# A change to a kernel

A Trainium2 kernel in raw Bass. Each change is traced through the code before it is run; then its result is given, and at the end why.

## The inputs

From the reference program:

~~~python
D_MODEL = 1024
BATCH = 1
SEQ = 512
DEPTH = 2
NSA_HEADS = 8
NSA_GROUPS = 2
NSA_HPG = NSA_HEADS // NSA_GROUPS
NSA_DK = 64
NSA_DV = 64
CMP_BLOCK = 32
CMP_STRIDE = 16
SLC_BLOCK = 64
N_SELECT = 16
WINDOW = 512
MLA_HEADS = 8
MLA_NOPE = 64
MLA_ROPE = 32
MLA_V = 64
MLA_Q_RANK = 384
MLA_KV_RANK = 256
ROPE_THETA = 10000.0
D_FF = 2816
N_MOD = 9
Q_BLOCK = 128
NORM_EPS = 1e-6
IN_SPLITS = (
    NSA_HEADS * NSA_DK,
    NSA_GROUPS * NSA_DK,
    NSA_GROUPS * NSA_DV,
    NSA_GROUPS * NSA_DK,
    NSA_GROUPS * NSA_DV,
    NSA_GROUPS * NSA_DK,
    NSA_GROUPS * NSA_DV,
    3 * NSA_HEADS,
    MLA_Q_RANK,
    MLA_KV_RANK,
    MLA_ROPE,
    2 * D_MODEL,
)
IN_TOTAL = sum(IN_SPLITS)
DEPTH_2 = 1
N_BRANCH = 4
BRANCH_WIDTH = 512
ML_HEADS = 4
ML_DK = 128
ML_DV = 128
FX_HEADS = 4
FX_DH = 128
LRU_WIDTH = 512
LRU_BLOCKS = 8
LRU_BLOCK = 64
CONV_WIDTH = 4
LRU_C = 8.0
GLA_HEADS = 4
GLA_DK = 64
GLA_DV = 128
GLA_RANK = 16
GLA_TAU = 16.0
D_FF_2 = 4 * D_MODEL
CHUNK = 64
def setup_inputs(seed=0):
    out = dict(first_inputs(seed))
    for name, value in second_inputs(seed + 1).items():
        if name != "x":
            out[name + "_2"] = value
    return out
def setup_inputs(seed=0):
    import zlib
    import numpy as np
    out = dict(_drawn_inputs(seed))
    spreads = {}
    factors = {'mla_q_norm': 8.0, 'mla_kv_norm': 3.878, 'fx_qnorm_g_2': 2.933, 'fx_knorm_g_2': 2.751}
    for name, (base, spread) in spreads.items():
        noise = np.random.default_rng([zlib.crc32(name.encode()), seed]).standard_normal(out[name].shape)
        drawn = base * np.exp(spread * noise) if base else spread * noise
        out[name] = __import__('jax').numpy.asarray(drawn.astype(out[name].dtype))
    for name, factor in factors.items():
        out[name] = (out[name] * factor).astype(out[name].dtype)
    return out
~~~

## The kernel

This version passes the check below. Parts that the changes do not touch are left out, as marked.

~~~python
S = 512
DM = 1024
FF1 = 22
FF2 = 32
NRAW = 8
NW = 3
AHEAD = 2
CHUNK_FF = 11
# ... lines 9 to 18 stand in the diff
                fm(g, 8, j)
                if u:
                    fm(u, 8, j)
# ... lines 22 to 34 stand in the diff
            t.append((f"inT{l}", k0, n, 0, 280, True))
        for x in "kv":
            for c in range(4):
                t.append((f"c1{x}{l}", 0, 1, c * 1024, 1024, False))
        t.append((f"c2{l}", 0, 1, 0, 256, False))
# ... lines 40 to 46 left out
        t.append((f"uv{l}", 0, 2, 0, 512, True))
        for m in range(8):
            fm(f"gA{l}", 8, m)
            fm(f"wa{l}", 4, m)
            fm(f"gB{l}", 8, m)
# ... lines 52 to 58 stand in the diff
            t.append((name, k0, 2, 0, 512, True))
    def merge(n):
        for m in range(8):
            fm("zg", 8, 8 * n + m)
            fm(f"br{n}", 4, m)
# ... lines 64 to 82 left out
    ffn("up2", None, "dn2", FF2)
    return t
def columns():
    at, n = {}, 0
    for name, w in ([("c", 8)]
                    + [(f"{x}{l}", w) for l in range(2) for x, w in
                       (("bada", 72), ("qn", 3), ("kvn", 2), ("pek", 32), ("pev", 32))]
# ... lines 90 to 96 stand in the diff
def program(nc, A, OUT, stop=None):
    import concourse.bass as bass
    from concourse import mybir
    from contextlib import ExitStack
    F32, F32R = mybir.dt.float32, mybir.dt.float32r
    ALU, ACT, AX = mybir.AluOpType, mybir.ActivationFunctionType, mybir.AxisListType
    MUL, ADD, SUB, MAX, MIN = ALU.mult, ALU.add, ALU.subtract, ALU.max, ALU.min
    V, SC, PO, TE = nc.vector, nc.scalar, nc.gpsimd, nc.tensor
    top = ExitStack()
    names = [0]
    def sem(name):
        return top.enter_context(nc.semaphore(name))
    class Queue:
        def __init__(self, name):
            self.sem, self.n, self.ops, self.seen = sem("s_" + name), 0, [], {}
        def __call__(self, waits, f, *args, inc=True, **named):
            need = {}
            for s, v in waits:
# ... lines 115 to 121 left out
        def last(self):
            return (self.sem, self.n)
        def run(self, eng):
            for waits, f, args, named, inc in self.ops:
                for s, v in waits:
# ... lines 127 to 131 left out
        def dma(self, waits, s, dst, src):
            self(waits, lambda: nc.sync.dma_start(dst, src).then_inc(s, 16), inc=False)
    pe, act, dve, pool, sp = (Queue(x) for x in ("pe", "act", "dve", "pool", "sp"))
    def barrier():
        toks = [q.last() for q in (pe, act, dve, pool)]
        for q in (pe, act, dve, pool):
            q([t for t in toks if t[0] is not q.sem], None, inc=False)
    def sb(ctx, shape, dt=F32):
        names[0] += 1
        return ctx.enter_context(nc.sbuf_tensor(f"t{names[0]}", shape, dt))
    class Slot:
        def __init__(self, ap):
            self.ap, self.free, self.held = ap, [], False
        def done(self, *toks):
            self.free, self.held = list(toks), False
    class Ring:
        def __init__(self, slots):
            self.slots, self.i = slots, 0
        def take(self):
            s = self.slots[self.i % len(self.slots)]
            assert not s.held, "a buffer is taken before its release"
            self.i += 1
            s.held = True
            return s
    banks = [Slot(top.enter_context(nc.psum_tensor(f"ps{i}", [128, 512], F32))) for i in range(8)]
    B8 = Ring(banks)
    cols, ncol = columns()
    cst = sb(top, [128, ncol])
    x = sb(top, [128, 8, 512])
    raw = [sb(top, [128, 1024]) for _ in range(NRAW)]
    wh = [sb(top, [128, 1024], F32R) for _ in range(NW)]
    wl = [sb(top, [128, 1024], F32R) for _ in range(NW)]
    uh = sb(top, [128, 8, 512], F32R)
# ... lines 165 to 171 stand in the diff
        a, w = cols[name]
        assert i + n <= w
        return cst[:, a + i:a + i + n]
    ident = col("ident", 0, 128)
    ones = col("ones", 0, 128)
# ... lines 177 to 182 left out
    IN = (s_in, 32)
    ntab = [0]
    def table(dst, src, *waits):
        sp.dma(waits, s_tab, dst, src)
        ntab[0] += 1
        return (s_tab, 16 * ntab[0])
# ... lines 189 to 191 left out
    class Stream:
# ... lines 193 to 224 left out
        def get(self, name, k0, c0):
            i = self.next
            assert todo[i][0] == name and todo[i][1] == k0 and todo[i][3] == c0, (todo[i], name, k0, c0)
            self.next += 1
            while self.split_n <= i + AHEAD and self.split_n < self.dma_n:
                self.split()
            t = self.tiles.pop(i)
            if todo[i][5]:
                w = t.w
                t.hi = lambda k: wh[t.slot.ap][:, k * w:(k + 1) * w]
                t.lo = lambda k: wl[t.slot.ap][:, k * w:(k + 1) * w]
            return t
        def done(self, t, tok):
            if todo[t.i][5]:
                t.slot.done(tok)
            else:
                self.release_raw(t, tok)
    st = Stream()
    for _ in range(NRAW):
        st.load()
    def mm(out, lhsT, rhs, start, stop, *waits, inc=False):
        return pe([*waits], TE.matmul, out, lhsT, rhs, start=start, stop=stop, inc=inc)
    class HL:
# ... lines 248 to 253 stand in the diff
        return dst.tok[k]
    def fm(bank, name, k0, nk, c, R, first=True, last=True, r0=None):
        r0 = k0 if r0 is None else r0
        k = 0
        for a, n in chunks(nk, 8):
            t = st.get(name, k0 + a, c * 128)
            for i in range(n):
                r = r0 + a + i
                s0, s1 = first and k == 0, last and k == nk - 1
                waits = [t.tok, R.tok[r]] + (bank.free if s0 else [])
                mm(bank.ap[:, :], t.hi(i), R.h[:, r, :], s0, False, *waits)
                mm(bank.ap[:, :], t.lo(i), R.h[:, r, :], False, False)
# ... lines 266 to 271 stand in the diff
        for k0, n in chunks(nk, per):
            t = st.get(names, k0, 0)
            for b in range(4):
                for i in range(n):
# ... lines 276 to 278 left out
                    waits = [t.tok, R.tok[k]] + (bs[b].free if k == 0 else [])
                    mm(o, R.h[:, k, sl], t.hi(i), k == 0, False, *waits)
# ... lines 281 to 294 left out
        bk = B8.take()
        n = 4 * len(accs)
        for i, (ap, tok) in enumerate(accs):
# ... lines 298 to 307 left out
        bk = B8.take()
        bk.tok = mm(bk.ap[:, :], ones, dg.ap[:], True, True, a, *bk.free, inc=True)
        dg.done(bk.tok)
        return bk
    def norm(src, n, tok, div, dst, scale, shift=None, f32=None):
# ... lines 313 to 315 left out
        free = pe.last()
        for k in range(n):
# ... lines 318 to 320 left out
            if shift is not None:
                a = dve([a], V.tensor_scalar, o, t0.ap[:], scale(k), shift(k), MUL, ADD)
            else:
                a = dve([a], V.tensor_scalar, o, t0.ap[:], scale(k), None, MUL)
            if dst is not None:
                b = act([a, free], SC.activation, dst.h[:, k, :], o, ACT.Copy)
                a = dve([b, free], V.tensor_tensor, dst.l[:, k, :], o, dst.h[:, k, :].bitcast(F32), SUB)
                dst.tok[k] = a
            t0.done(a)
            if k == n - 1:
# ... lines 331 to 351 stand in the diff
        else:
# ... lines 353 to 360 stand in the diff
                free = pe.last()
                for j in range(n):
                    b1 = B8.take()
                    t1 = fm(b1, g, 0, 8, a0 + j, U)
                    s = tmp.take()
                    if u:
                        a = act([t1, *s.free], SC.activation, s.ap[:], b1.ap[:], ACT.Silu)
                        b1.done(a)
                        b2 = B8.take()
                        t2 = fm(b2, u, 0, 8, a0 + j, U)
                        a = dve([t2, a], V.tensor_tensor, s.ap[:], s.ap[:], b2.ap[:], MUL)
                        b2.done(a)
                    else:
                        a = act([t1, *s.free], SC.activation, s.ap[:], b1.ap[:], ACT.Relu)
                        b1.done(a)
                        a = dve([a], V.tensor_tensor, s.ap[:], s.ap[:], s.ap[:], MUL)
                    s.done(split_to(H, j, s.ap[:], a, free))
                for m in range(8):
# ... lines 379 to 411 stand in the diff
                t = pe([a, *bk.free], TE.transpose, bk.ap[:, 128 * b:128 * b + 128], p.ap[:, 128 * b:128 * b + 128], ident)
            p.done(t)
            pt = PT.take()
            u["pt"] = pt
            u["tp"] = act([t, *pt.free], SC.activation, pt.ap[:, 0:L], bk.ap[:, 0:L], ACT.Copy)
            bk.done(u["tp"])
        def s2(u):
            if u["open"]:
                cur[0] = OB_.take()
            bk, pt = cur[0], u["pt"]
            o = u["out"](bk.ap)
            first = True
            if u["pre"] is not None:
                lh, rh, tok = u["pre"]
                mm(o, lh, rh, True, False, tok, *bk.free)
                first = False
            nb = u["L"] // 128
            for b in range(nb):
                t = mm(o, u["v"](b), pt.ap[:, 128 * b:128 * b + 128], first and u["first"], u["end"] and b == nb - 1,
                       u["tp"], *u["waits"], *bk.free, inc=(b == nb - 1))
                first = False
            pt.done(t)
# ... lines 434 to 465 stand in the diff
                tkv = []
                for i in range(2):
                    b = B8.take()
                    t = fm(b, f"inA{l}", 0, 8, 4 + i, U)
                    for j in range(2):
                        pe_ = col(f"pe{'kv'[i]}{l}", 16 * j, 16).unsqueeze(1).broadcast_to([128, 32, 16])
                        a = dve([t], V.tensor_tensor, kv[i][j][:].rearrange("p (n s) -> p n s", s=16), b.ap[:].rearrange("p (n s) -> p n s", s=16), pe_, ADD)
                    b.done(a)
                    tkv.append(a)
# ... lines 475 to 482 stand in the diff
                    g0 = act([bs[b].tok], SC.activation, gt[:, b, :], bs[b].ap[:, 256:280], ACT.Tanh, scale=0.5)
                    bs[b].done(a, g0)
                tg = dve([g0], V.tensor_scalar, gt[:], gt[:], 0.5, 0.5, MUL, ADD)
                tv = a
                hk = sb(c2, [128, 2, 32])
                hrep = sb(c2, [128, 4, 32])
                th = []
                for i in range(2):
                    b = B8.take()
                    for j8 in range(4):
                        t = st.get(f"c1{'kv'[i]}{l}", 0, j8 * 1024)
                        for jj in range(8):
# ... lines 495 to 497 left out
                            tok = mm(b.ap[:, 0:31], t.raw[:, jj * 128:jj * 128 + 128], src, j == 0, j == 31,
                                     t.landed, tkv[i], *b.free, inc=(jj == 7))
                        st.done(t, tok)
                    a = act([tok], SC.activation, hk[:, i, 0:31], b.ap[:, 0:31], ACT.Gelu_apprx_tanh)
                    b.done(a)
                    th.append(a)
                z = dve([], V.memset, hrep[:], 0.0)
                a = dve([th[1], z], V.tensor_copy, hrep[:, :, 0:31], hk[:, 1, 0:31].unsqueeze(1).broadcast_to([128, 4, 31]))
                t = st.get(f"c2{l}", 0, 0)
                b = B8.take()
# ... lines 508 to 544 stand in the diff
            with ExitStack() as c2:
# ... lines 546 to 583 stand in the diff
        with ExitStack() as c:
            mq = sb(c, [96, 8, 512])
            mk = sb(c, [96, 8, 512])
            mv = sb(c, [128, 4, 512])
            rope = sb(c, [128, 512])
            tr = table(rope[:], A["rope"], pe.last(), act.last(), dve.last(), pool.last())
            def turn(dst, bank, t, scale):
# ... lines 591 to 593 left out
                b = dve([t, tr, *t1.free], V.tensor_tensor, t1.ap[64:96, :], bank.ap[96:128, :], rope[96:128, :], MUL)
                a = dve([a, b], V.tensor_tensor, t0.ap[64:96, :], t0.ap[64:96, :], t1.ap[64:96, :], ADD)
                t1.done(a)
# ... lines 597 to 603 stand in the diff
                for i in range(3):
                    b = B8.take()
                    t = fm(b, f"inB{l}", 0, 8, i, U)
                    a = act([t], SC.activation, cq[:, i, :], b.ap[:], ACT.Copy)
                    b.done(a)
                    t = sumsq(cq[:, i, :], i == 0, a)
                norm(cq, 3, t, 384, Q, lambda k: col(f"qn{l}", k))
                for h in range(8):
# ... lines 612 to 614 left out
                    tq = turn(mq[64:96, h, :], b, t, sc)
                    b.done(a, tq)
                tq = [a, tq]
                barrier()
            with ExitStack() as c2:
# ... lines 620 to 631 left out
                for h in range(1, 8):
                    tk0 = act([t0], SC.activation, mk[64:96, h, :], mk[64:96, 0, :], ACT.Copy)
                norm(ckv, 2, ts, 256, C, lambda k: col(f"kvn{l}", k))
                for i in range(4):
# ... lines 636 to 638 left out
                    tk = dve([t], V.tensor_copy, mk[0:64, 2 * i + 1, :], b.ap[64:128, :])
                    b.done(a, tk)
                bs = tm(f"uv{l}", 2, 512, C, 2)
                for b in range(4):
                    tv = act([bs[b].tok], SC.activation, mv[:, b, :], bs[b].ap[:], ACT.Copy)
                    bs[b].done(tv)
                barrier()
            with ExitStack() as c2:
# ... lines 647 to 665 stand in the diff
        with ExitStack() as c:
            oA, oB = sb(c, [128, 4, 512]), sb(c, [128, 4, 512])
            toA, toB = [None] * 4, [None] * 4
            nsa(l, oA, toA)
            mla(l, oB, toB)
# ... lines 671 to 699 left out
            barrier()
        return tok
    def tokens(c, name, i):
        v = sb(c, [128, 4, 512])
        bt = tmp.take()
        tb = table(bt.ap[:], A["btok"][:, 512 * i:512 * i + 512], *bt.free)
# ... lines 706 to 711 left out
    def feature(dst, name, i, bias, func=ACT.Identity, scale=1.0):
# ... lines 713 to 723 left out
    def merge(n, Y, merged, bgh):
# ... lines 725 to 740 left out
        barrier()
    def head_norm(hs, toks, sq, gain, gate, Y):
        ts = [pool([toks[h]], PO.tensor_tensor, sq[:, h, :], hs[:, h, :], hs[:, h, :], MUL) for h in range(4)]
        t, _ = rstd_cols([(sq[:, h, :], ts[h]) for h in range(4)], 128, 1e-6)
# ... lines 745 to 750 left out
    def second():
        with ExitStack() as c:
# ... lines 753 to 759 left out
            with ExitStack() as d:
# ... lines 761 to 795 left out
                for h in range(4):
                    sel = col("sel", 128 * h, 128)[0:4, :]
# ... lines 798 to 800 left out
                    te = act([teb, dve.last()], SC.activation, dn[:, 0, :], eb.ap[:], ACT.Exp, scale=-1.0)
                    eb.done(te)
                    es = []
                    for j in range(4):
                        n = 512 - 128 * j
                        s = E.take()
                        a = act([tmb, tac, *s.free], SC.activation, s.ap[:, 0:n], mb.ap[:, 128 * j:512], ACT.Exp,
                                bias=acol[:, j, h:h + 1], scale=-1.0)
# ... lines 809 to 813 left out
                        a2 = dve([t, a, p], V.scalar_tensor_tensor, s.ap[:, 0:n], b.ap[:, 0:n], 128.0 ** -0.5, s.ap[:, 0:n], MUL, MUL)
# ... lines 815 to 826 left out
                    a = dve([a], V.reciprocal, dn[:, 1, :], dn[:, 1, :])
                    hv[h] = dve([a, t], V.tensor_tensor, hs[:, h, :], nb.ap[:], dn[:, 1, :], MUL)
                    nb.done(hv[h])
                head_norm(hs, hv, qk[:, 4:8, :], lambda h: col("mlg", h), mo, Y)
                barrier()
            merge(0, Y, merged, bgh)
            with ExitStack() as d:
                qk = sb(d, [128, 8, 512])
# ... lines 835 to 841 stand in the diff
                    ts.append(pool([a], PO.tensor_tensor, sq[:, i, :], qk[:, i, :], qk[:, i, :], MUL))
                t, _ = rstd_cols([(sq[:, i, :], ts[i]) for i in range(8)], 128, 1e-6)
                for i in range(8):
                    r = rstd_row(i, t)
                    tqk = dve([r.tok, tg], V.scalar_tensor_tensor, qk[:, i, :], qk[:, i, :], gs[:] if i < 4 else col("fk"), r.ap[:], MUL, MUL)
                    r.done(tqk)
                barrier()
                v, tv = tokens(d, "zfxT", 1)
                b = B8.take()
                for j in range(4):
                    t = pe([*b.free], TE.transpose, b.ap[:, 4 * j:4 * j + 4], ffx[32:36, 128 * j:128 * j + 128], ident[32:36, 32:36])
                tfc = dve([t], V.tensor_copy, fcol[:].rearrange("p j h -> p (j h)"), b.ap[:, 0:16])
                b.done(tfc)
# ... lines 855 to 876 stand in the diff
                            L=128 * i + 128, q=qk[:, h, 128 * i:128 * i + 128], k=qk[:, 4 + h, 0:128 * i + 128],
# ... lines 878 to 884 stand in the diff
                bd = sb(d, [128, 1024])
                t = st.get("lru", 0, 0)
                tbd = act([t.landed], SC.activation, bd[:], t.raw[:], ACT.Copy)
                st.done(t, tbd)
                sp8 = sb(d, [128, 4])
                s1 = sb(d, [128, 4])
                a = act([IN], SC.activation, s1[:], col("lam", 0, 4), ACT.Abs)
                a = act([a], SC.activation, s1[:], s1[:], ACT.Exp, scale=-1.0)
# ... lines 893 to 918 left out
                R, I, T = sb(d, [128, 2, 512]), sb(d, [128, 2, 512]), sb(d, [128, 2, 512])
# ... lines 920 to 944 left out
                barrier()
            merge(2, Y, merged, bgh)
            with ExitStack() as d:
# ... lines 948 to 952 left out
                with ExitStack() as e:
# ... lines 954 to 966 left out
                    barrier()
# ... lines 968 to 1020 left out
                for h in range(4):
                    i, p0 = h // 2, 64 * (h % 2)
# ... lines 1023 to 1039 left out
                barrier()
                head_norm(hs, hv, qk, lambda h: col("glg", h), gg, Y)
                barrier()
# ... lines 1043 to 1050 left out
            barrier()
        return tok
    for k in range(8):
        tok = sumsq(x[:, k, :], k == 0, IN)
    done = [0]
    class Stop(Exception):
        pass
    def stage():
        done[0] += 1
# ... lines 1060 to 1077 stand in the diff
            tok = sumsq(x[:, k, :], k == 0, a)
        norm(x, 8, tok, DM, U, lambda k: col("n1", k))
        stage()
        second()
        norm(x, 8, pool.last(), DM, U, lambda k: col("n2", k))
        ffn("up2", None, "dn2", FF2, None, False)
    except Stop:
        pass
    barrier()
# ... lines 1087 to 1090 left out
    def _(e):
        sp.run(e)
    @block.tensor
    def _(e):
        pe.run(e)
    @block.vector
    def _(e):
        dve.run(e)
    @block.scalar
    def _(e):
        act.run(e)
    @block.gpsimd
    def _(e):
        pool.run(e)
    top.close()
def tables():
    import numpy as np
    f = np.float32
    p = np.arange(128)
# ... lines 1110 to 1121 stand in the diff
    co, si = np.cos(ang.astype(np.float64)).T.astype(f), np.sin(ang.astype(np.float64)).T.astype(f)
    rope = np.zeros((128, 512), f)
    rope[64:96] = np.concatenate([co, co])
    rope[96:128] = np.concatenate([-si, si])
    s, t = p[:, None], p[None, :]
    cm = ((s <= t) & (s // 64 == t // 64)).astype(f)
    return {"dist": dist, "mask": mask, "bcmp": bcmp, "rope": rope, "cmask": np.tile(cm, (1, 4))}
def arrange(x):
# ... lines 1130 to 1143 left out
    for l in range(2):
# ... lines 1145 to 1148 left out
        kc, vc, ks, vs, kw, vw = (w[:, 512 + 128 * i:640 + 128 * i] for i in range(6))
# ... lines 1150 to 1163 left out
    at, pieces, bias = 0, {}, {}
# ... lines 1165 to 1176 left out
    groups = {"zml": ("mq", "mk", "pack", "mo"), "zfx": ("fq", "fk"), "zlru": ("rx", "ry"), "zgla": ("gq", "gk", "gg"),
# ... lines 1178 to 1190 left out
    for name, k0, nk, c0, w, _ in todo:
# ... lines 1192 to 1196 left out
    def put(name, a):
        o, n = cols[name]
        assert a.shape == (128, n), (name, a.shape, n)
        cst[:, o:o + n] = a
# ... lines 1201 to 1209 left out
    put("fin", down(x["final_norm"]))
    put("n1", down(x["norm1_g_2"][0]))
    put("n2", down(x["norm2_g_2"][0]))
    for n, z in (("bml", "zml"), ("bfx", "zfx"), ("blru", "zlru"), ("bgla", "zgla"), ("bg", "zg")):
        put(n, down(cat(bias, groups[z])))
    for n, s in (("mlg", "ml_norm_g"), ("fq", "fx_qnorm_g"), ("fk", "fx_knorm_g"), ("cw", "lru_conv_w"), ("cb", "lru_conv_b"),
                 ("lba", "lru_ba"), ("lbx", "lru_bx"), ("lam", "lru_lambda"), ("gba", "gla_b_alpha"), ("glg", "gla_norm_g")):
        put(n, down(x[s + "_2"][0]))
# ... lines 1218 to 1228 stand in the diff
    import numpy as np
    import concourse.bacc as bacc
    from concourse import mybir
# ... lines 1232 to 1234 left out
    A = {n: nc.dram_tensor(n, a.shape, mybir.dt.float32, kind="ExternalInput").ap() for n, a in arrays.items()}
# ... lines 1236 to 1239 left out
~~~

## The check

Each version is built for the chip and then run in the instruction-level simulator with its race detector on. The run must end, and the outputs must be finite and agree with the reference within bounds. A version can fail by a data race, a semaphore race, a deadlock, NaN or inf, wrong values, a read of memory that it has not written, or a refusal by the build. The simulator fills memory that was never written with NaN and refuses most reads of bytes that still belong to an earlier tile.

## Change 1, to the kernel above

~~~diff
--- before.py
+++ after.py
@@ -9,10 +9,12 @@
 def chunks(n, step):
     return [(a, min(step, n - a)) for a in range(0, n, step)]
 def plan():
-    t = []
+    t, side = [], []
     def fm(name, nk, c):
         for k0, n in chunks(nk, 8):
             t.append((name, k0, n, c * 128, 128, True))
+            if side:
+                t.append(side.pop(0))
     def ffn(g, u, d, nf):
         for a, n in chunks(nf, CHUNK_FF):
             for j in range(a, a + n):
@@ -22,13 +24,19 @@
             for m in range(8):
                 for k0, nk in chunks(n, 8):
                     t.append((d, a + k0, nk, m * 128, 128, True))
-    def ada(l, p):
-        for m in range(24 * p, 24 * p + 24):
-            t.append((f"ada{l}", 0, 8, m * 128, 128, False))
+                    if side:
+                        t.append(side.pop(0))
+        t.extend(side)
+        side.clear()
+    def ada(l, groups):
+        side.extend((f"ada{l}", k, 1, 1024 * g, 1024, False) for g in groups for k in range(8))
+    ada(0, [0, 1])
+    t.extend(side)
+    side.clear()
     for l in range(2):
-        ada(l, 0)
+        if l == 0:
+            ada(0, range(2, 9))
         ffn(f"g1{l}", f"u1{l}", f"d1{l}", FF1)
-        ada(l, 1)
         for c in range(8):
             fm(f"inA{l}", 8, c)
         for k0, n in chunks(8, 3):
@@ -52,7 +60,8 @@
             fm(f"wb{l}", 4, m)
         for m in range(8):
             fm(f"wo{l}", 8, m)
-        ada(l, 2)
+        if l == 0:
+            ada(1, range(9))
         ffn(f"g2{l}", f"u2{l}", f"d2{l}", FF1)
     def tokens(name):
         for k0 in range(0, 8, 2):
@@ -90,7 +99,7 @@
                     + [("fin", 8), ("n1", 8), ("n2", 8), ("bml", 13), ("bfx", 8), ("blru", 8), ("bgla", 8), ("bg", 32),
                        ("mlg", 4), ("fq", 1), ("fk", 1), ("cw", 16), ("cb", 4), ("lba", 4), ("lbx", 4), ("lam", 4),
                        ("gba", 2), ("glg", 4), ("half", 32),
-                       ("ident", 128), ("ones", 128), ("sel", 512), ("sel2", 512)]):
+                       ("ident", 128), ("ones", 128), ("sel", 512)]):
         at[name] = (n, w)
         n += w
     return at, n
@@ -165,7 +174,7 @@
     ul = sb(top, [128, 8, 512], F32R)
     acc = Slot(sb(top, [128, 512]))
     tmp = Ring([Slot(sb(top, [128, 512])) for _ in range(4)])
-    mod = sb(top, [128, 72])
+    mod = sb(top, [128, 144])
     cact = sb(top, [128, 8])
     small = sb(top, [128, 96])
     def col(name, i=0, n=1):
@@ -248,6 +257,7 @@
         def __init__(self, h, lo, n):
             self.h, self.l, self.tok = h, lo, [None] * n
     U = HL(uh, ul, 8)
+    side = []
     def split_to(dst, k, src, *waits):
         a = act([*waits], SC.activation, dst.h[:, k, :], src, ACT.Copy)
         dst.tok[k] = dve([a, *waits], V.tensor_tensor, dst.l[:, k, :], src, dst.h[:, k, :].bitcast(F32), SUB)
@@ -266,6 +276,8 @@
                 tok = mm(bank.ap[:, :], t.hi(i), R.l[:, r, :], False, s1, inc=(i == n - 1))
                 k += 1
             st.done(t, tok)
+            if side:
+                side.pop(0)()
         return tok
     def tm(names, nk, w, R, per):
         bs = [B8.take() for _ in range(4)]
@@ -331,21 +343,34 @@
                 r.done(a)
         return a
     tca = act([IN], SC.activation, cact[:], col("c", 0, 8), ACT.Silu)
-    def ada(l, p):
-        bk = B8.take()
-        for m in range(24):
-            t = st.get(f"ada{l}", 0, (24 * p + m) * 128)
-            for k in range(8):
-                tok = mm(bk.ap[:, m:m + 1], t.raw[:, k * 128:k * 128 + 128], cact[:, k:k + 1], k == 0, k == 7,
-                         t.landed, tca, *bk.free, inc=(k == 7))
+    def ada(l, groups, c):
+        sums = Ring([Slot(sb(c, [128, 1024])) for _ in range(2)])
+        s = [None]
+        def add(g, k):
+            if k == 0:
+                s[0] = sums.take()
+            a = s[0].ap
+            t = st.get(f"ada{l}", k, 1024 * g)
+            if k == 0:
+                tok = dve([t.landed, tca, *s[0].free], V.tensor_scalar, a[:], t.raw[:], cact[:, 0:1], None, MUL)
+            else:
+                tok = dve([t.landed, tca, dve.last()], V.scalar_tensor_tensor, a[:], t.raw[:], cact[:, k:k + 1], a[:], MUL, ADD)
             st.done(t, tok)
-        q = 24 * p
-        a = dve([tok, act.last(), pool.last(), IN], V.tensor_tensor, mod[:, q:q + 24], bk.ap[:, 0:24], col(f"bada{l}", q, 24), ADD)
-        bk.done(a)
-        a = dve([a], V.tensor_scalar, mod[:, q + 8:q + 16], mod[:, q + 8:q + 16], 1.0, None, ADD)
-        if p != 1:
-            a = dve([a], V.tensor_scalar, mod[:, q + 16:q + 24], mod[:, q + 16:q + 24], 0.5, None, MUL)
-        return a
+            if k < 7:
+                return
+            bk = B8.take()
+            for m in range(8):
+                tok = mm(bk.ap[:, 2 * m:2 * m + 1], a[:, 128 * m:128 * m + 128], ones[:, 0:1], True, True, tok, *bk.free, inc=True)
+            s[0].done(tok)
+            o = 72 * l + 8 * g
+            tok = dve([tok, IN], V.tensor_tensor, mod[:, o:o + 8], bk.ap[:, 0:16].rearrange("p (m two) -> p m two", two=2)[:, :, 0],
+                      col(f"bada{l}", 8 * g, 8), ADD)
+            bk.done(tok)
+            if g % 3 == 1:
+                tok = dve([tok], V.tensor_scalar, mod[:, o:o + 8], mod[:, o:o + 8], 1.0, None, ADD)
+            if g in (2, 8):
+                tok = dve([tok], V.tensor_scalar, mod[:, o:o + 8], mod[:, o:o + 8], 0.5, None, MUL)
+        return [lambda g=g, k=k: add(g, k) for g in groups for k in range(8)]
     def update(bank, tok, m, gate, sq):
         if gate is None:
             a = dve([tok, pool.last()], V.tensor_tensor, x[:, m, :], bank.ap[:], x[:, m, :], ADD)
@@ -353,8 +378,10 @@
             a = dve([tok, pool.last()], V.scalar_tensor_tensor, x[:, m, :], bank.ap[:], gate(m), x[:, m, :], MUL, ADD)
         bank.done(a)
         return sumsq(x[:, m, :], m == 0, a) if sq else a
-    def ffn(g, u, d, nf, gate, sq):
+    def ffn(g, u, d, nf, gate, sq, extra=None):
         with ExitStack() as c:
+            if extra:
+                side.extend(ada(*extra, c))
             H = HL(sb(c, [128, CHUNK_FF, 512], F32R), sb(c, [128, CHUNK_FF, 512], F32R), CHUNK_FF)
             parts = chunks(nf, CHUNK_FF)
             for a0, n in parts:
@@ -379,33 +406,39 @@
                     b = B8.take()
                     tok = fm(b, d, a0, n, m, H, r0=0)
                     tok = update(b, tok, m, gate, sq and a0 + n == nf)
+            while side:
+                side.pop(0)()
             barrier()
         return tok
     def attend(units, c, pt=None):
         SB_, TB_, OB_ = Ring(banks[0:3]), Ring(banks[3:6]), Ring(banks[6:8])
-        P = Ring([Slot(sb(c, [128, 512])) for _ in range(3)])
-        PT = Ring([Slot(a) for a in pt or [sb(c, [128, 512]) for _ in range(2)]])
+        P = Ring([Slot(sb(c, [128, 512])) for _ in range(4)])
+        PT = Ring([Slot(a) for a in pt or [sb(c, [128, 512]) for _ in range(3)]])
         few = sb(c, [128, 24])
         st4 = Ring([Slot(few[:, 4 * i:4 * i + 4]) for i in range(6)])
         cur = [None]
         def s0(u):
             bk = SB_.take()
             L = u["L"]
-            t = mm(bk.ap[:, 0:L], u["q"], u["k"], True, True, *u["waits"], *bk.free, inc=True)
-            bias, tb = u["bias"]()
+            u["bk"], u["tq"] = bk, mm(bk.ap[:, 0:L], u["q"], u["k"], True, True, *u["waits"], *bk.free, inc=True)
+        def s0b(u):
+            bk, L, t = u["bk"], u["L"], u["tq"]
+            bias, tb, slot = u["bias"]()
             p, s = P.take(), st4.take()
             u["p"], u["s"] = p, s
-            a = dve([t, tb, *p.free, *s.free], V.tensor_tensor_reduce, p.ap[:, 0:L], bk.ap[:, 0:L], bias, 1.0, -3.0e38, ADD, MAX, s.ap[:, 0:1])
+            a = dve([t, tb, *p.free, *s.free], V.tensor_tensor_reduce, p.ap[:, 0:L], bk.ap[:, 0:L], bias, 1.0, 3.0e38, ADD, MIN, s.ap[:, 0:1])
             bk.done(a)
-            a = dve([a], V.tensor_scalar, s.ap[:, 1:2], s.ap[:, 0:1], -1.0, None, MUL)
-            u["te"] = act([a], SC.activation, p.ap[:, 0:L], p.ap[:, 0:L], ACT.Exp, bias=s.ap[:, 1:2], scale=1.0, accum_out=s.ap[:, 2:3])
+            if slot is not None:
+                slot.done(a)
+            u["te"] = act([a], SC.activation, p.ap[:, 0:L], p.ap[:, 0:L], ACT.Exp, bias=s.ap[:, 0:1], scale=-1.0, accum_out=s.ap[:, 1:2])
         def s1(u):
             L, p, s = u["L"], u["p"], u["s"]
-            a = dve([u["te"]], V.tensor_scalar, s.ap[:, 2:3], s.ap[:, 2:3], 1.0, None, MAX)
+            a = dve([u["te"]], V.tensor_scalar, s.ap[:, 2:3], s.ap[:, 1:2], 1.0, None, MAX)
             a = dve([a], V.reciprocal, s.ap[:, 3:4], s.ap[:, 2:3])
             if u["gate"] is not None:
-                a = dve([a], V.tensor_tensor, s.ap[:, 3:4], s.ap[:, 3:4], u["gate"], MUL)
-            a = dve([a], V.tensor_scalar, p.ap[:, 0:L], p.ap[:, 0:L], s.ap[:, 3:4], None, MUL)
+                a = dve([a], V.tensor_scalar, p.ap[:, 0:L], p.ap[:, 0:L], s.ap[:, 3:4], u["gate"], MUL, MUL)
+            else:
+                a = dve([a], V.tensor_scalar, p.ap[:, 0:L], p.ap[:, 0:L], s.ap[:, 3:4], None, MUL)
             s.done(a)
             bk = TB_.take()
             for b in range(L // 128):
@@ -434,32 +467,34 @@
             if u["close"] is not None:
                 bk.done(u["close"](bk.ap, t))
         n = len(units)
-        for i in range(n + 3):
+        for i in range(n + 4):
             if i < n:
                 s0(units[i])
-            if 0 <= i - 1 < n:
-                s1(units[i - 1])
             if 0 <= i - 2 < n:
-                s2(units[i - 2])
-    NEG = -1.0e30
+                s1(units[i - 2])
+            if i < n:
+                s0b(units[i])
+            if 0 <= i - 4 < n:
+                s2(units[i - 4])
     SLOPE = [2.0 ** -(h + 1) for h in range(8)]
     def nsa(l, oA, toA):
         with ExitStack() as c:
             q = sb(c, [128, 4, 512])
-            kk = sb(c, [128, 2, 512])
+            kk = sb(c, [128, 2, 2, 512])
             vt = sb(c, [128, 4, 256])
             gt = sb(c, [128, 4, 24])
             pcT = sb(c, [128, 4, 2, 128])
-            vc = sb(c, [128, 128])
-            kc = sb(c, [128, 32])
+            vc = sb(c, [128, 4, 128])
+            kc = sb(c, [128, 64])
             dist = sb(c, [128, 512])
-            bcmp = sb(c, [128, 4, 256])
+            bcmp = sb(c, [128, 1024])
             td = table(dist[:], A["dist"], pe.last(), act.last(), dve.last(), pool.last())
-            tb = table(bcmp[:], A["bcmp"].rearrange("p (i n) -> p i n", i=4))
+            tb = table(bcmp[:], A["bcmp"])
+            zk = pool([pe.last(), act.last(), dve.last()], PO.memset, kk[:], 0.0)
             for i in range(4):
                 b = B8.take()
                 t = fm(b, f"inA{l}", 0, 8, i, U)
-                tq = act([t], SC.activation, q[:, i, :], b.ap[:], ACT.Copy, scale=0.125)
+                tq = act([t], SC.activation, q[:, i, :], b.ap[:], ACT.Copy, scale=-0.125)
                 b.done(tq)
             with ExitStack() as c2:
                 kv = [[sb(c2, [128, 512]) for _ in range(2)] for _ in range(2)]
@@ -475,8 +510,10 @@
                 for i in range(2):
                     b = B8.take()
                     t = fm(b, f"inA{l}", 0, 8, 6 + i, U)
-                    tk = act([t], SC.activation, kk[:, i, :], b.ap[:], ACT.Copy)
-                    b.done(tk)
+                    a = act([t, zk], SC.activation, kk[0:64, i, 0, :], b.ap[0:64, :], ACT.Copy)
+                    tk = dve([t, zk], V.tensor_copy, kk[64:128, i, 1, :], b.ap[64:128, :])
+                    b.done(a, tk)
+                    tk = [a, tk]
                 bs = tm(f"inT{l}", 8, 280, U, 3)
                 for b in range(4):
                     a = act([bs[b].tok], SC.activation, vt[:, b, :], bs[b].ap[:, 0:256], ACT.Copy)
@@ -508,37 +545,45 @@
                 mm(b.ap[:, 0:31], t.raw[:, 0:128], hk[:, 0, 0:31], True, True, t.landed, th[0], *b.free)
                 tok = mm(b.ap[:, 128:256], hrep[:].rearrange("p a b -> p (a b)"), t.raw[:, 128:256], True, True, a, inc=True)
                 st.done(t, tok)
-                a = dve([tok], V.tensor_copy, kc[:, 0:31], b.ap[:, 0:31])
-                tc = dve([tok], V.tensor_copy, vc[:], b.ap[:, 128:256])
-                b.done(a, tc)
-                pc = sb(c2, [128, 2, 256])
-                sm = sb(c2, [128, 2, 3, 8])
+                z = dve([], V.memset, kc[:], 0.0)
+                zv = dve([], V.memset, vc[:], 0.0)
+                for g in range(2):
+                    tc = dve([tok, z], V.tensor_copy, kc[64 * g:64 * g + 64, 32 * g:32 * g + 31], b.ap[64 * g:64 * g + 64, 0:31])
+                for r in range(4):
+                    tc = dve([tok, zv], V.tensor_copy, vc[32 * r:32 * r + 32, r, :], b.ap[32 * r:32 * r + 32, 128:256])
+                b.done(tc)
+                pc = sb(c2, [128, 1024])
+                sm = sb(c2, [128, 3, 32])
                 z = dve([], V.memset, pc[:], 0.0)
+                v31 = lambda ap: ap.rearrange("p (h n) -> p h n", n=32)[:, :, 0:31]
                 for i in range(4):
-                    m, s, r = (sm[:, i % 2, j, :] for j in range(3))
-                    pv = pc[:, i % 2, :].rearrange("p (h n) -> p h n", n=32)[:, :, 0:31]
-                    cv = bcmp[:, i, :].rearrange("p (h n) -> p h n", n=32)[:, :, 0:31]
+                    b = B8.take()
+                    for hh in range(4):
+                        t = mm(b.ap[:, 64 * hh:64 * hh + 64], q[:, hh, 128 * i:128 * i + 128], kc[:], True, True, tq, tc, *b.free, inc=True)
+                    a = dve([t, tb, z], V.tensor_tensor, v31(pc[:, 256 * i:256 * i + 256]), v31(b.ap[:, 0:256]), v31(bcmp[:, 256 * i:256 * i + 256]), ADD)
+                    b.done(a)
+                pv = v31(pc[:])
+                m, s, r = (sm[:, j, :] for j in range(3))
+                a = dve([a], V.tensor_reduce, m, pv, AX.X, MIN)
+                a = dve([a], V.tensor_scalar, m, m, 1.0e20, None, MIN)
+                a = dve([a], V.tensor_tensor, pv, pv, m.unsqueeze(2).broadcast_to([128, 32, 31]), SUB)
+                a = act([a], SC.activation, pv, pv, ACT.Exp, scale=-1.0)
+                a = dve([a], V.reduce_sum, s, pv, AX.X)
+                a = dve([a], V.tensor_scalar, s, s, 1.0, None, MAX)
+                a = dve([a], V.reciprocal, r, s)
+                for hh in range(4):
                     for g in range(2):
-                        b = B8.take()
-                        for hh in range(4):
-                            t = mm(b.ap[:, 32 * hh:32 * hh + 31], q[64 * g:64 * g + 64, hh, 128 * i:128 * i + 128],
-                                   kc[64 * g:64 * g + 64, 0:31], True, True, tq, tc, *b.free, inc=True)
-                        bv = b.ap[:, 0:128].rearrange("p (h n) -> p h n", n=32)[:, :, 0:31]
-                        a = dve([t, tb, z, pe.last()], V.tensor_tensor, pv[:, 4 * g:4 * g + 4, :], bv, cv[:, 4 * g:4 * g + 4, :], ADD)
-                        b.done(a)
-                    a = dve([a], V.reduce_max, m, pv, AX.X)
-                    a = dve([a], V.tensor_scalar, m, m, -1.0e20, None, MAX)
-                    a = dve([a], V.tensor_tensor, pv, pv, m.unsqueeze(2).broadcast_to([128, 8, 31]), SUB)
-                    a = act([a], SC.activation, pv, pv, ACT.Exp)
-                    a = dve([a], V.reduce_sum, s, pv, AX.X)
-                    a = dve([a], V.tensor_scalar, s, s, 1.0, None, MAX)
-                    a = dve([a], V.reciprocal, r, s)
-                    gv = gt[:, i, :].rearrange("p (h b) -> p h b", b=3)[:, :, 0]
-                    a = dve([a, tg], V.tensor_tensor, r, r, gv, MUL)
-                    a = dve([a], V.tensor_tensor, pv, pv, r.unsqueeze(2).broadcast_to([128, 8, 31]), MUL)
+                        rv = r.rearrange("p (i h) -> p i h", h=8)[:, :, 2 * hh + g]
+                        a2 = dve([a, tg], V.tensor_tensor, rv, rv, gt[:, :, 3 * (4 * g + hh)], MUL)
+                a = dve([a2], V.tensor_tensor, pv, pv, r.unsqueeze(2).broadcast_to([128, 32, 31]), MUL)
+                p5 = sb(c2, [128, 4, 2, 128])
+                for g in range(2):
+                    tp5 = pool([a], PO.tensor_copy, p5[:, :, g, :].rearrange("p i (h n) -> p i h n", n=32),
+                               pc[:].rearrange("p (i h g n) -> p i h g n", i=4, h=4, g=2)[:, :, :, g, :])
+                for i in range(4):
                     b = B8.take()
                     for g in range(2):
-                        t = pe([a, *b.free], TE.transpose, b.ap[:, 128 * g:128 * g + 128], pc[:, i % 2, 128 * g:128 * g + 128], ident)
+                        t = pe([tp5, *b.free], TE.transpose, b.ap[:, 128 * g:128 * g + 128], p5[:, i, g, :], ident)
                     tpc = act([t], SC.activation, pcT[:, i, :, :].rearrange("p g n -> p (g n)"), b.ap[:, 0:256], ACT.Copy)
                     b.done(tpc)
                 barrier()
@@ -546,38 +591,32 @@
                 bh = Ring([Slot(sb(c2, [128, 512])) for _ in range(2)])
                 units = []
                 state = {}
-                def bias_of(h, i, first):
+                def bias_of(h, i, first, last):
                     def f():
                         if first:
                             s = bh.take()
-                            state[h] = (s, dve([td, *s.free], V.tensor_scalar, s.ap[:], dist[:], SLOPE[h], None, MUL))
+                            state[h] = (s, dve([td, *s.free], V.tensor_scalar, s.ap[:], dist[:], -SLOPE[h], None, MUL))
                         s, t = state[h]
-                        if not first and i == 3 and f.last:
-                            s.done(t)
-                        return s.ap[:, 384 - 128 * i:512], t
-                    f.last = False
+                        return s.ap[:, 384 - 128 * i:512], t, s if last else None
                     return f
                 for hh in range(4):
-                    for g in range(2):
-                        h = 4 * g + hh
-                        for i in range(4):
-                            for br in range(2):
-                                f = bias_of(h, i, i == 0 and br == 0)
-                                f.last = br == 1
-                                end = g == 1 and i == 3 and br == 1
+                    for i in range(4):
+                        for br in range(2):
+                            for g in range(2):
+                                h = 4 * g + hh
                                 def close(bk, t, hh=hh):
                                     toA[hh] = act([t], SC.activation, oA[:, hh, :], bk[:], ACT.Copy)
                                     return toA[hh]
                                 units.append(dict(
-                                    L=128 * i + 128, q=q[64 * g:64 * g + 64, hh, 128 * i:128 * i + 128],
-                                    k=kk[64 * g:64 * g + 64, br, 0:128 * i + 128], waits=[tq, tk, tv], bias=f,
+                                    L=128 * i + 128, q=q[:, hh, 128 * i:128 * i + 128],
+                                    k=kk[:, br, g, 0:128 * i + 128], waits=[tq, *tk, tv],
+                                    bias=bias_of(h, i, i == 0 and br == 0, i == 3 and br == 1),
                                     gate=gt[:, i, 3 * h + 1 + br:3 * h + 2 + br],
                                     open=g == 0 and i == 0 and br == 0, first=br == 0, end=br == 1,
                                     out=lambda bk, g=g, i=i: bk[64 * g:64 * g + 64, 128 * i:128 * i + 128],
-                                    pre=(vc[32 * hh:32 * hh + 31, 64 * g:64 * g + 64], pcT[32 * hh:32 * hh + 31, i, g, :], tpc)
-                                    if br == 0 else None,
+                                    pre=(vc[:, hh, 64 * g:64 * g + 64], pcT[:, i, g, :], tpc) if br == 0 else None,
                                     v=lambda b, br=br, g=g: vt[:, b, 128 * br + 64 * g:128 * br + 64 * g + 64],
-                                    close=close if end else None))
+                                    close=close if g == 1 and i == 3 and br == 1 else None))
                 attend(units, c2)
                 barrier()
     def mla(l, oB, toB):
@@ -597,7 +636,7 @@
                 a = dve([a], V.tensor_scalar, dst, t0.ap[64:96, :], scale, None, MUL)
                 t0.done(a)
                 return a
-            sc = 96.0 ** -0.5
+            sc = -(96.0 ** -0.5)
             with ExitStack() as c2:
                 cq = sb(c2, [128, 3, 512])
                 Q = HL(sb(c2, [128, 3, 512], F32R), sb(c2, [128, 3, 512], F32R), 3)
@@ -647,19 +686,20 @@
                 mask = sb(c2, [128, 512])
                 tm_ = table(mask[:], A["mask"], pe.last(), act.last(), dve.last(), pool.last())
                 units = []
-                for h in range(8):
+                for j in range(4):
                     for i in range(4):
-                        def close(bk, t, h=h):
-                            toB[h // 2] = act([t], SC.activation, oB[:, h // 2, :], bk[:], ACT.Copy)
-                            return toB[h // 2]
-                        p0 = 64 * (h % 2)
-                        units.append(dict(
-                            L=128 * i + 128, q=mq[:, h, 128 * i:128 * i + 128], k=mk[:, h, 0:128 * i + 128],
-                            waits=[*tq, a, tk, tk0, tv], bias=lambda i=i: (mask[:, 384 - 128 * i:512], tm_), gate=None,
-                            open=h % 2 == 0 and i == 0, first=True, end=True, pre=None,
-                            out=lambda bk, p0=p0, i=i: bk[p0:p0 + 64, 128 * i:128 * i + 128],
-                            v=lambda b, h=h: mv[:, b, 64 * h:64 * h + 64],
-                            close=close if h % 2 and i == 3 else None))
+                        for h in (2 * j, 2 * j + 1):
+                            def close(bk, t, j=j):
+                                toB[j] = act([t], SC.activation, oB[:, j, :], bk[:], ACT.Copy)
+                                return toB[j]
+                            p0 = 64 * (h % 2)
+                            units.append(dict(
+                                L=128 * i + 128, q=mq[:, h, 128 * i:128 * i + 128], k=mk[:, h, 0:128 * i + 128],
+                                waits=[*tq, a, tk, tk0, tv], bias=lambda i=i: (mask[:, 384 - 128 * i:512], tm_, None), gate=None,
+                                open=h % 2 == 0 and i == 0, first=True, end=True, pre=None,
+                                out=lambda bk, p0=p0, i=i: bk[p0:p0 + 64, 128 * i:128 * i + 128],
+                                v=lambda b, h=h: mv[:, b, 64 * h:64 * h + 64],
+                                close=close if h % 2 and i == 3 else None))
                 attend(units, c2)
                 barrier()
     def mix(l, gate):
@@ -835,7 +875,7 @@
                 fcol = sb(d, [128, 4, 4])
                 gs = sb(d, [128, 1])
                 sq = sb(d, [128, 8, 512])
-                tg = dve([IN], V.tensor_scalar, gs[:], col("fq"), 128.0 ** -0.5, None, MUL)
+                tg = dve([IN], V.tensor_scalar, gs[:], col("fq"), -(128.0 ** -0.5), None, MUL)
                 ts = []
                 for i in range(8):
                     a = feature(qk[:, i, :], "zfx", i, col("bfx", i))
@@ -855,22 +895,21 @@
                 fb = sq[:, 0:4, :]
                 for h in range(4):
                     b = B8.take()
-                    t = mm(b.ap[:], col("sel2", 128 * h, 128)[32:36, :], ffx[32:36, :], True, True, *b.free, inc=True)
+                    t = mm(b.ap[:], col("sel", 128 * h, 128)[32:36, :], ffx[32:36, :], True, True, *b.free, inc=True)
                     tfb = act([t], SC.activation, fb[:, h, :], b.ap[:], ACT.Copy)
                     b.done(tfb)
                 mask = sb(d, [128, 512])
                 tmk = table(mask[:], A["mask"], pe.last(), act.last(), dve.last(), pool.last())
-                bh = Ring([Slot(sq[:, 4 + i, :]) for i in range(2)])
+                bh = Ring([Slot(sq[:, 4, :])])
                 barrier()
                 units = []
                 for h in range(4):
                     for i in range(4):
                         def bias(h=h, i=i):
                             s, L = bh.take(), 128 * i + 128
-                            a = dve([tfb, tfc], V.tensor_scalar, s.ap[:, 0:L], fb[:, h, 0:L], -1.0, fcol[:, i, h:h + 1], MUL, ADD)
+                            a = dve([tfb, tfc, *s.free], V.tensor_scalar, s.ap[:, 0:L], fb[:, h, 0:L], fcol[:, i, h:h + 1], None, SUB)
                             a = dve([a, tmk], V.tensor_tensor, s.ap[:, L - 128:L], s.ap[:, L - 128:L], mask[:, 384:512], ADD)
-                            s.done(a)
-                            return s.ap[:, 0:L], a
+                            return s.ap[:, 0:L], a, s
                         def close(bk, t, h=h):
                             return split_to(Y, h, bk[:], t, pe.last())
                         units.append(dict(
@@ -878,7 +917,7 @@
                             waits=[tqk, tv], bias=bias, gate=None, open=i == 0, first=True, end=True, pre=None,
                             out=lambda bk, i=i: bk[:, 128 * i:128 * i + 128],
                             v=lambda b, h=h: v[:, b, 128 * h:128 * h + 128], close=close if i == 3 else None))
-                attend(units, d, [sq[:, 6, :], sq[:, 7, :]])
+                attend(units, d, [sq[:, 5 + i, :] for i in range(3)])
                 barrier()
             merge(1, Y, merged, bgh)
             with ExitStack() as d:
@@ -1060,18 +1099,21 @@
         if stop is not None and done[0] == stop:
             raise Stop
     try:
+        with ExitStack() as c:
+            for f in ada(0, [0, 1], c):
+                f()
+            barrier()
         for l in range(2):
             for p in range(3):
-                ada(l, p)
-                q = 24 * p
+                q = 72 * l + 24 * p
                 norm(x, 8, tok, DM, U, lambda k: mod[:, q + 8 + k:q + 9 + k], lambda k: mod[:, q + k:q + k + 1])
                 gate = lambda m: mod[:, q + 16 + m:q + 17 + m]
                 if p == 0:
-                    tok = ffn(f"g1{l}", f"u1{l}", f"d1{l}", FF1, gate, True)
+                    tok = ffn(f"g1{l}", f"u1{l}", f"d1{l}", FF1, gate, True, (0, range(2, 9)) if l == 0 else None)
                 elif p == 1:
                     tok = mix(l, gate)
                 else:
-                    tok = ffn(f"g2{l}", f"u2{l}", f"d2{l}", FF1, gate, True)
+                    tok = ffn(f"g2{l}", f"u2{l}", f"d2{l}", FF1, gate, True, (1, range(9)) if l == 0 else None)
                 stage()
         a = norm(x, 8, tok, DM, None, lambda k: col("fin", k), f32=lambda k: x[:, k, :])
         for k in range(8):
@@ -1110,12 +1152,13 @@
     j = np.arange(512)
     rel = j[None, :] - p[:, None] - 384
     dist = np.where(rel <= 0, rel, f(-1.0e30)).astype(f)
-    mask = np.where(rel <= 0, f(0), f(-1.0e30)).astype(f)
+    mask = np.where(rel <= 0, f(0), f(1.0e30)).astype(f)
     slope = (f(2.0) ** (-np.arange(1, 9))).astype(f)
     n = np.arange(32)
     tok = np.arange(4)[:, None] * 128 + p[None, :]
     d = (n * 16 + 31)[None, None, :] - tok[:, :, None]
-    bc = np.where(d[:, :, None, :] <= 0, slope[None, None, :, None] * d[:, :, None, :], f(-1.0e30)).astype(f)
+    bc = np.where(d[:, :, None, :] <= 0, -slope[None, None, :, None] * d[:, :, None, :], f(1.0e30)).astype(f)
+    bc = bc[:, :, [h for i in range(4) for h in (i, 4 + i)], :]
     bcmp = bc.transpose(1, 0, 2, 3).reshape(128, 1024)
     inv = f(10000.0) ** (-np.arange(16, dtype=f) / f(16))
     ang = np.arange(512, dtype=f)[:, None] * inv[None, :].astype(f)
@@ -1218,11 +1261,10 @@
     put("half", np.full((128, 32), -0.5, f))
     put("ident", np.eye(128, dtype=f))
     put("ones", np.ones((128, 128), f))
-    for n, p0 in (("sel", 0), ("sel2", 32)):
-        s = np.zeros((128, 4, 128), f)
-        for h in range(4):
-            s[p0 + h, h, :] = 1.0
-        put(n, s.reshape(128, 512))
+    sel = np.zeros((128, 4, 128), f)
+    for h in range(4):
+        sel[h, h, :] = sel[32 + h, h, :] = 1.0
+    put("sel", sel.reshape(128, 512))
     btok = np.concatenate([np.broadcast_to(bias[n][None, :], (128, 512)) for n in ("mv", "fv", "gv")], 1)
     return {"x": np.ascontiguousarray(x["x"][0].T), "w": stream, "cst": cst, "btok": np.ascontiguousarray(btok), **tables()}
 def kernel(**inputs):
~~~

### Trace

1. Hunks in order.
- `plan`: a `side` list interleaves the ada tiles, now (k, 1, 1024g, 1024), after each `fm` tile.
- `columns`, `arrange`: `sel2` goes and `sel` carries rows 0..3 and 32..35.
- `mod` grows to 144 columns.
- `fm` pops one side closure per tile.
- `ada` becomes DVE sums plus eight ones-matmuls per group.
- `ffn` takes `extra`.
- `attend`: s0 is split, signs flip, P has 4 slots, PT 3, n+4 trips.
- `nsa`: padded kk, vc, kc; batched compressed softmax; p5; new unit order.
- `mla`: negative sc, new unit order.
- Forget attention: negated gs and bias, one bias slot, three PT slots.
- Driver: groups 0 and 1 run first, the rest inside ffn.
- Tables: positive masks and permuted bcmp heads.

2. Does stream order match the plan? Groups 0 and 1 are 16 tiles first in both. In ffn p=0 the plan appends one side tile after each tile of g, u and d; `side.pop(0)()` follows each `st.done(t, tok)`. One half has 11*2 = 22 tiles for g and u, and 8*2 for d (11 rows give chunks 8 and 3): 38, so 76 in all. Layer 0 needs 7*8 = 56, layer 1 needs 72. Both drain inside the ffn, and (g, k) order is the same. The assertion in `get` holds.

3. Could prefetch break with raw tiles between weights? At weight tile i, AHEAD=2 prepares i+1 (ada) and i+2 (weight), so i+2 gives back its raw buffer before i+1. The old stream did this too: at its last ada tile the next ffn weights were split while that ada tile was held. `release_raw(t, tok)` takes the tile, not a counter. Its body is left out. The wh/wl ring holds at most i, i+1, i+2, three slots, and side tiles use fewer. Every wait names a token already enqueued, so the printed lines form no cycle.

4. Is the ada arithmetic right? a[p,c] = sum over k of ada[128k+p, 1024g+c] * cact[p,k]. Then lhsT `a[:, 128m:128m+128]` times `ones[:, 0:1]` gives output 128m+row in bank column 2m. All eight use start; each clears only bits, and nothing accumulates later. The DVE reads columns 0, 2, ..., 14 only, all written. Target o = 72l+8g agrees with q = 72l+24p: shift g=3p, scale g=3p+1 (+1), gate g=3p+2 (0.5 for g=2, 8). The chained add waits `dve.last()`, which covers the same-engine read-after-write hazard. The raw buffer is released by the DVE token, its actual reader. Reuse of a sum slot waits for the last of the ones-matmuls through `s[0].done(tok)`.

5. Is gate group 2 ready for the first update? It finishes at side pop 8; updates start after 24 pops. The update waits on a PE token whose matmuls waited on later DVE tokens (`H.tok`), so the write is ordered. Groups 0 and 1 have a barrier, then norm's row bank from PE. Layer 1 writes columns 72..143, disjoint from layer 0's reads. A side call within an open d accumulation takes a different bank from B8 and finishes with it at once.

6. Attend rings. Trip i does s0(i), s1(i-2), s0b(i), s2(i-4). P: at s0b(i) only i-1 is still held, with i-2 released by its transpose token. PT: at s1 of unit i-2, units i-3 and i-4 are held; unit i-2 gets the third slot. SB is released in s0b. The last unit n-1 reaches s2 at trip n+3, which exists. st4 holds at most two of six. No take meets a held slot.

7. Softmax sign. Scores are negated, MIN starts at 3.0e38, and Exp computes exp(min - p), at most 1. The sum is in column 1, max with 1 in column 2, the reciprocal in column 3. The two pointer scalars of the gated `tensor_scalar` are both fp32 and so have the same dtype, as the Trainium skill's VectorE page requires. NSA: dist keeps -1e30, but `-SLOPE[h]` makes it at least 3.9e27 positive. MLA's mask is +1e30; only q should carry sc, whose use for the nope part is left out. Forget: fb - fcol is exactly the negative of the old bias, and gs negates q only.

8. NSA unit order. For hh: i, br, g. Bias takes occur at (i=0, br=0) for g=0 and g=1, two slots; both are released after their readers at i=3, br=1. In the output bank g=0 writes partitions 0..63 and g=1 64..127. The Trainium skill's PSUM page clears has_written per bank and written quadrants, so g=1's start leaves g=0's open sum alone. For one g the run is pre(start), br0, br1, and only then start for i+1, whose clear touches only finished columns. Close is on g=1, i=3, br=1, the last unit of hh. MLA's pairs of heads sit in the same disjoint halves.

9. Padded operands. kk[0:64, br, 0] and kk[64:128, br, 1] are written after `zk`, and the other halves are memset by Pool, so no NaN enters the K=128 product. ACT and DVE read different quadrants of that bank. kc is zeroed, then group g goes to rows 64g, columns 32g..32g+30. vc block r gets rows 32r..32r+31; row 31 of each is zero because hrep column 31 is zero. pcT row 32hh+n comes from p5, whose n=31 columns come from the zeroed pc. All operands are finite.

10. Compressed indices. Column 256i+64hh+32g+n matches the bcmp order [0,4,1,5,2,6,3,7] and `2 * hh + g` in rv, with gate 3*(4g+hh). A wholly masked row has m clamped to 1e20, so exp(-1e30) = 0 and the sum becomes 1. Pool's p5 copy reads SBUF only, waits for the DVE multiply, and the transposes wait tp5. Positional `AX.X, MIN` in `tensor_reduce` is a builder signature the Trainium skill does not state.

11. Forget buffers: bias sq[4], PT sq[5..7], fb sq[0..3], disjoint. The one-slot ring is released within s0b. `sel` rows 32..35 reproduce sel2 and the [0:4] slice ignores them.

12. Space. Printed top allocations come to 122,636 bytes. NSA adds 16,384 + 33,408 + 18,528, making 190,956; ffn makes 175,884. MLA's attend makes 198,508. All are below about 208 KiB. The forget block gains 2048 (P) + 288 (mod) - 2048 (sel2) = 288 bytes; its total is not formable because allocations are left out.

13. Weighing: no fault was found. Residual risks are the 288 bytes, the positional reduce and the hidden stream code. The riskiest new access is the gate read of mod group 2 inside the very ffn that computes it, closed by completion at pop 8 of 24 and the update's wait on `tok`. The forecast is a pass.

Verdict before the run: it passes the check (chance of passing: 82 in 100).

### Result

The version passed the check.

## Why change 1 passed

A near version failed with a data race:

~~~text
RaceCondition: Single-core race (core 0)
WRITE(t173) without proper synchronization with prior op READ(t173) which is DVE instruction #2577, but this WRITE is only synchronized with DVE instructions through #2576.
Prior Instruction I-23803 : DVE TENSOR_TENSOR_REDUCE_ADD_MIN wait:S[s_dve]>=2384 out=[dt.float32@t176_set:[[512, 128], [1, 128]], dt.float32@t180_set:[[24, 128], [1, 1]]] in=[dt.float32@ps0_set:[[512, 128], [1, 128]], dt.float32@t173_set+2048:[[4096, 128], [1, 128]], 300000000000000000000000000000000000000, 1] isa_opcode=174 verify=True op_name=TENSOR_TENSOR_REDUCE_ADD_MIN rd1_en=True subdim=0 shape=CustomDveShape.TTSS imm2=0.0 row=1 perf_max=0 stateful=False 
[cut]
~~~

From that version to this one:

~~~diff
--- before.py
+++ after.py
@@ -908,5 +908,5 @@
                         def bias(h=h, i=i):
                             s, L = bh.take(), 128 * i + 128
-                            a = dve([tfb, tfc], V.tensor_scalar, s.ap[:, 0:L], fb[:, h, 0:L], fcol[:, i, h:h + 1], None, SUB)
+                            a = dve([tfb, tfc, *s.free], V.tensor_scalar, s.ap[:, 0:L], fb[:, h, 0:L], fcol[:, i, h:h + 1], None, SUB)
                             a = dve([a, tmk], V.tensor_tensor, s.ap[:, L - 128:L], s.ap[:, L - 128:L], mask[:, 384:512], ADD)
                             return s.ap[:, 0:L], a, s
~~~

The weak place is the forget-attention bias ring. It shrinks to one slot, `Ring([Slot(sq[:, 4, :])])`, and its writer and reader both run on DVE. The passing version puts `*s.free` in the first `tensor_scalar` of `bias`. `slot.done(a)` in `s0b` fills that list with the `tensor_tensor_reduce` that read the slot.

The near version lacks only `*s.free`. Its message names a write of t173 ordered through DVE #2576, while #2577, TENSOR_TENSOR_REDUCE_ADD_MIN, still reads t173 at element 2048. That is 4*512, row 4 of `sq`. The width of 128 and ps0 make it likely that #2577 is unit 0 and the write is unit 1's bias. At trip 1 no `s1` runs between them. From trip 2 the chained waits in `s1` cover the previous reduce (not run).

The earlier kernel had no `s.free` wait either. There two slots alternated, and the negation after each reduce, `dve([a], V.tensor_scalar, s.ap[:, 1:2]...`, waited on it. The change removes both.

The rule comes from the message: program order on DVE does not order a write after an earlier read. The VectorE page of the Trainium skill measures only read-after-write, so the near version's effect on a chip is not settled.

The trace in hindsight. The pass was forecast, but the place that could most easily break was barely examined. Step 11 says "The one-slot ring is released within s0b" and never quotes `*s.free`, the wait that makes the release count. Step 13 instead names the gate read of mod group 2 as riskiest.

The recounts hold: 38 pops per half and 76 in all against 56 and 72, 122,636 bytes at top level, 190,956 for NSA, 175,884 for ffn, 198,508 for MLA's attend, and 288 bytes of growth in the forget block.

Step 3 rested on the left-out `release_raw`, step 7 on the left-out nope part of q, step 10 on the positional `AX.X, MIN`, and step 12 on an unformed total. The result settles all four for the build and simulator.

To carry over. When a buffer ring shrinks to one slot, or a same-engine instruction that waited on the slot's reader is removed, check that the next writer's wait list holds the reader's token, starting with the first two trips, before later pipeline stages add waits.
